# A change to a kernel

A Trainium2 kernel in raw Bass. Each change is traced through the code before it is run; then its result is given, and at the end why.

## The inputs

From the reference program:

~~~python
D_MODEL = 1024
BATCH = 1
SEQ = 128
DEPTH = 1
DEC_BATCH = 1
DEC_SEQ = 512
PAST_LEN = 128
GRID_W = 64
CONV_WIDTH = D_MODEL // 2
DN_HEADS = 4
DN_DK = (D_MODEL // 2) // DN_HEADS
DN_DV = (D_MODEL // 2) // DN_HEADS
DN_KEY = DN_HEADS * DN_DK
DN_VAL = DN_HEADS * DN_DV
CHUNK = 64
D_FF = 2816
N_MOD = 9
EPS = 1e-6
PROJ_DIM = 3 * CONV_WIDTH + 2 * DN_KEY + 2 * DN_VAL + 4 * DN_HEADS
SPLITS = [CONV_WIDTH, 2 * CONV_WIDTH, 3 * CONV_WIDTH,
          3 * CONV_WIDTH + 2 * DN_KEY + DN_VAL,
          3 * CONV_WIDTH + 2 * DN_KEY + 2 * DN_VAL]
kernel_name = "hybrid_conv_gdn_macaron_diffusion_step"
_drawn_inputs = setup_inputs
def setup_inputs(seed: int = 0) -> dict:
    key = jax.random.key(seed)
    ks = jax.random.split(key, 24)
    nrm = lambda k, shape, s: jax.random.normal(k, shape, jnp.float32) * s
    gain = lambda k, shape: 1.0 + 0.02 * jax.random.normal(k, shape, jnp.float32)
    dt = jnp.exp(jax.random.uniform(ks[15], (DEPTH, 2, DN_HEADS), jnp.float32,
                                    np.log(1e-3), np.log(1e-1)))
    return {
        "x_prompt": nrm(ks[0], (BATCH, SEQ, D_MODEL), 1.0),
        "x_sample": nrm(ks[1], (DEC_BATCH, DEC_SEQ, D_MODEL), 1.0),
        "state_dn_fwd": nrm(ks[2], (DEC_BATCH, DEPTH, DN_HEADS, DN_DK, DN_DV), 1.0),
        "state_dn_bwd": nrm(ks[3], (DEC_BATCH, DEPTH, DN_HEADS, DN_DK, DN_DV), 1.0),
        "c": nrm(ks[4], (DEC_BATCH, D_MODEL), 1.0),
        "c_ctx": nrm(ks[5], (D_MODEL,), 1.0),
        "w_ada": nrm(ks[6], (DEPTH, D_MODEL, N_MOD * D_MODEL), 0.5 * D_MODEL ** -0.5),
        "b_ada": nrm(ks[7], (DEPTH, N_MOD * D_MODEL), 0.02),
        "norm_ffn1": gain(ks[8], (DEPTH, D_MODEL)),
        "w_ffn1_in": nrm(ks[9], (DEPTH, D_MODEL, 2 * D_FF), D_MODEL ** -0.5),
        "w_ffn1_out": nrm(ks[10], (DEPTH, D_FF, D_MODEL), D_FF ** -0.5),
        "norm_mix": gain(ks[11], (DEPTH, D_MODEL)),
        "w_mix_in": nrm(ks[12], (DEPTH, D_MODEL, PROJ_DIM), D_MODEL ** -0.5),
        "conv_w": nrm(ks[13], (DEPTH, 3, CONV_WIDTH), 3 ** -0.5),
        "dn_conv_w": nrm(ks[14], (DEPTH, 3, 2 * DN_KEY + DN_VAL), 3 ** -0.5),
        "dn_a_log": jnp.log(jax.random.uniform(ks[16], (DEPTH, 2, DN_HEADS), jnp.float32, 1.0, 16.0)),
        "dn_dt_bias": dt + jnp.log(-jnp.expm1(-dt)),
        "dn_norm": gain(ks[17], (DEPTH, DN_DV)),
        "w_mix_out": nrm(ks[18], (DEPTH, CONV_WIDTH + DN_VAL, D_MODEL), (CONV_WIDTH + DN_VAL) ** -0.5),
        "norm_ffn2": gain(ks[19], (DEPTH, D_MODEL)),
        "w_ffn2_in": nrm(ks[20], (DEPTH, D_MODEL, 2 * D_FF), D_MODEL ** -0.5),
        "w_ffn2_out": nrm(ks[21], (DEPTH, D_FF, D_MODEL), D_FF ** -0.5),
        "norm_final": gain(ks[22], (D_MODEL,)),
    }
def setup_inputs(seed=0):
    import zlib
    import numpy as np
    out = dict(_drawn_inputs(seed))
    spreads = {}
    factors = {'state_dn_bwd': 2.887,
     'norm_ffn1': 8.0,
     'dn_norm': 64.0,
     'norm_ffn2': 21.738,
     'norm_final': 7.935}
    for name, (base, spread) in spreads.items():
        noise = np.random.default_rng([zlib.crc32(name.encode()), seed]).standard_normal(out[name].shape)
        drawn = base * np.exp(spread * noise) if base else spread * noise
        out[name] = __import__('jax').numpy.asarray(drawn.astype(out[name].dtype))
    for name, factor in factors.items():
        out[name] = (out[name] * factor).astype(out[name].dtype)
    return out
~~~

## The kernel

This version passes the check below. Parts that the changes do not touch are left out, as marked.

~~~python
from contextlib import ExitStack
import numpy as np
import concourse.bass as bass
from concourse import mybir
F32 = mybir.dt.float32
F32R = mybir.dt.float32r
BF16 = mybir.dt.bfloat16
ALU = mybir.AluOpType
ACT = mybir.ActivationFunctionType
P = 128
D = 1024
KD = D // P
# ... lines 13 to 24 left out
HEADS = 4
# ... lines 26 to 30 left out
BS = 16
# ... lines 32 to 34 left out
GROUPS_DN = 2 * NC
HPL = BPC * (BS * P + BS)
# ... lines 37 to 43 left out
U_MI = U_F1O + 3 * KD
U_MO = U_MI + 28
# ... lines 46 to 51 left out
A_MI = A_F1O + KD
A_MO = A_MI + 28
# ... lines 54 to 63 left out
def constants():
# ... lines 65 to 82 left out
    out[:, C_SUB:C_ROW] = (np.eye(BS) - np.triu(np.ones((BS, BS)), 1)).reshape(1, -1)
    return out
def hybrid_layer(nc, x_prompt, x_sample, state_f, state_b, c, c_ctx, w_ada, b_ada, norm1, w1i, w1o, norm_mix,
# ... lines 86 to 88 left out
    with ctx:
        sem = lambda name: ctx.enter_context(nc.semaphore(name))
        place = {"at": 16512}
        def sb(name, shape, dt, at=None):
            size = int(np.prod(shape[1:])) * (2 if dt == BF16 else 4)
            if at is None:
                at = place["at"]
                place["at"] += (size + 31) // 32 * 32
            return nc.alloc_sbuf_tensor_at(name, shape, dt, offset=at)
        x = sb("x", [P, KD, T], F32)
        at_h = place["at"]
        h_hi = sb("h_hi", [P, KD, T + 2], F32R)
# ... lines 101 to 106 stand in the diff
        at_wlo = place["at"]
        w_lo = sb("w_lo", [P, 2, KD * P], F32R)
        at_sa = place["at"]
# ... lines 110 to 112 left out
        at_ssq = place["at"]
# ... lines 114 to 124 left out
        ones_t = ones[:, 0:1].to_broadcast([P, P])
# ... lines 126 to 149 left out
        B = 4 * T
# ... lines 151 to 169 left out
        sel = sb("sel", [P, 2, 4, HEADS * BS], F32, at=at_g + 36 * B + 4096)
# ... lines 171 to 185 left out
        DT = per("DT")
        Erow, LTp, QKp, qgp = per("Erow"), per("LTp"), per("QKp"), per("qgp")
        spots = [at_g + 20 * B + 2048 * i for i in range(2)]
# ... lines 189 to 195 stand in the diff
        spots = [at_g + 40 * B + 2048 * i for i in range(4)] + [at_h + 2048 * i for i in range(18)] + \
                [at_g + 8 * B + 2048, at_g + 8 * B + 4096, at_g + 40 * B + 8192, at_g + 8 * B]
        one = lambda name: sb(name, [P, HEADS, P], F32, at=spots.pop(0))
# ... lines 199 to 208 left out
        W = per("W")
# ... lines 210 to 212 left out
        d_lt = nc.dram_tensor("d_lt", [(NC + 1) // 2, 2 * HEADS * HPL], F32).ap()
        d_qk, d_qg, d_ke = keep("d_qk", P * CW), keep("d_qg", P * CW), keep("d_ke", P * CW)
        d_sel = nc.dram_tensor("d_sel", [(NC + 1) // 2, 2 * 4 * P * HEADS * BS], F32).ap()
# ... lines 216 to 218 left out
        def view(t, dims):
            return bass.AP(tensor=t.tensor, offset=t.offset, ap=dims)
# ... lines 221 to 260 left out
        PART = (slice(0, TH), slice(TH, T))
        PARTW = (slice(0, TH), slice(TH, T + 2))
# ... lines 263 to 269 left out
        pk_in, solved = sem("pk_in"), sem("solved")
        in_s = in_x[3:5]
        w_in = [sem(f"w_in{s}") for s in range(2)]
        hi_ready, lo_ready, mm_done = sem("hi_ready"), sem("lo_ready"), sem("mm_done")
# ... lines 274 to 289 left out
        def seq(engine):
            count = [0]
            def link(instruction):
                count[0] += 1
                instruction.then_inc(dve_step, 1)
                engine.wait_ge(dve_step, count[0])
# ... lines 296 to 298 left out
        k_mm, u_read, kk_rdy = sem("k_mm"), sem("u_read"), sem("kk_rdy")
# ... lines 300 to 313 left out
        in_sel, st_sel, SEL_ST = pair("in_sel"), sem("st_sel"), 16 * 8
# ... lines 315 to 352 left out
            c0 = chunk(n, d)
            return d == 0 if c0 == 0 or chunk(n, 0) == chunk(n, 1) else n < (c0 if d else NC - c0)
# ... lines 355 to 361 stand in the diff
                        src[64 * d + m * odd:64 * d + m * odd + m, :, :])
            high = d if part == 2 else 1 - d
            return (view(d_sel[b, part * size + 2 * high * BS * BS:], [[BS * BS, 2], [4 * BS * BS, m // 2], [1, BS * BS]]),
                    src[64 * d + high:64 * d + 2 * m:2, :, :])
        block = ctx.enter_context(nc.Block())
        @block.sync
        def _(sp):
            for t in range(NC):
                src = x_prompt[0] if t == 0 else x_sample[0, (t - 1) * P:t * P, :]
                sp.dma_start(xin[:, t, :], src).then_inc(in_x[t], 16)
            def load_w(u, slot, src, kt, wait=True):
                if wait:
                    sp.wait_ge(lo_ready, u - 1)
                sp.dma_start(w_raw[:, slot, 0:kt * P].rearrange("p (k f) -> p k f", k=kt),
                             src).then_inc(w_in[slot], 16)
# ... lines 377 to 398 left out
            for u in range(2):
                load_w(u, u, w_in_v[0][:, :, u * FF:u * FF + P], KD, wait=False)
# ... lines 401 to 455 left out
            def prep_store(g):
# ... lines 457 to 464 left out
                sp.dma_start(view(d_qk[n, d], [[CW, P], [1, CW]]), QKp[d][:, :, :]).then_inc(st_qk[d], 16)
                if i > 0:
                    sp.wait_ge(qg_rdy[d], i)
# ... lines 468 to 481 stand in the diff
                for part in (0, 2) if b == 0 else range(4):
                    for d in range(2):
                        dst, src = solved_part(b, part, d)
                        sp.dma_start(dst, src).then_inc(st_sel, 16)
            def load_sel(n):
                if n > 1:
                    sp.wait_ge(*q_rdy(n - 2, 1))
                sp.wait_ge(st_sel, SEL_ST * (n // 2 + 1))
                for half in range(2):
                    sp.dma_start(sel[:, n % 2, 2 * half:2 * half + 2, :].rearrange("p a (h c) -> p (a h) c", c=BS),
                                 view(d_sel[n // 2, (2 * half * HEADS * chunks_of(n // 2) + n % 2) * P * BS:],
                                      [[BS, P], [chunks_of(n // 2) * P * BS, 2 * HEADS], [1, BS]])
# ... lines 494 to 499 left out
            for n in range(28):
                col = strip_col(n)
                load_w(U_MI + n, n % 2, w_mi_v[:, :, col:col + P], KD)
                if n == 1:
                    sp.wait_ge(mm_done, U_MI)
# ... lines 505 to 509 left out
                    sp.dma_start(sub["mask"][:, :, :], consts[:, C_SUB:C_SUB + BS * BS].rearrange(
                        "p (a b) -> p a b", a=BS)).then_inc(in_tri, 16)
                    sp.dma_start(gsm["adt"][:, 0:8], a_log.rearrange("a b h -> a (b h)").to_broadcast([P, 8])
                                 ).then_inc(in_tri, 16)
                    sp.dma_start(gsm["adt"][:, 8:16], dt_bias.rearrange("a b h -> a (b h)").to_broadcast([P, 8])
                                 ).then_inc(in_tri, 16)
                g = n - PREP0 - 4
                if 0 <= g < GROUPS_DN:
                    prep_store(g)
                if g == 5:
# ... lines 520 to 530 stand in the diff
                                 ).then_inc(in_lev, 16)
# ... lines 532 to 541 stand in the diff
                    sp.wait_ge(w_mm[d], n - 1)
                sp.wait_ge(st_qk[d], 16 * (3 * NC - 2))
                sp.dma_start(ke[d][:, :, :], view(d_ke[n, d], [[CW, P], [1, CW]])).then_inc(in_ke[d], 16)
            def load_o(n, d):
# ... lines 546 to 548 left out
                sp.dma_start(QK[d][:, :, :], view(d_qk[n, d], [[CW, P], [1, CW]])).then_inc(in_qk[d], 16)
                if n > 0:
                    sp.dma_start(qg[d][:, :, :], view(d_qg[n, d], [[CW, P], [1, CW]])).then_inc(in_qk[d], 16)
# ... lines 552 to 554 left out
            for d in range(2):
                load_ke(1, d)
            sp.wait_ge(tok_tr, 10)
# ... lines 558 to 565 stand in the diff
                load_o(n + 1, 0)
                if n + 2 < NC:
# ... lines 568 to 573 stand in the diff
                for b in range(2):
                    load_w(U_F2I + 2 * i + b, b, w_in_v[1][:, :, bass.ds(P * i + b * FF, P)], KD)
            sp.wait_ge(mm_done, U_F2I)
            load_pair(1, S0[1], 0, pair_cols(NP[1]))
            with sp.Fori(2, NP[1]) as i:
                for b in range(2):
                    load_w(U_F2I + 2 * i + b, b, w_in_v[1][:, :, bass.ds(P * i + b * FF, P)], KD)
            load_pairs(1)
            for b, (k0, k1) in enumerate(KO):
                load_w(U_F2O + 3 * KD + b, b % 2, w_out_v[1][:, k0:k1, P * (KD - 1):P * KD], k1 - k0)
# ... lines 584 to 589 left out
        def _(pe):
            def unit(u, slot, kt, hi, lo, a_slot, start=True, stop=True, k0=0, h_wait=None, wide=True,
                     between=lambda k: None):
                to, part = (accw, PARTW) if wide else (acc, PART)
                pe.wait_ge(lo_ready, u + 1)
# ... lines 595 to 606 left out
            def acc_wait(a_half, slot):
                if not (isinstance(a_half, int) and a_half == 0):
                    pe.wait_ge(acc_free[slot], a_half)
# ... lines 610 to 682 left out
            def first_pair():
# ... lines 684 to 689 left out
                for b in range(2):
                    pe.wait_ge(lo_ready, b + 1)
# ... lines 692 to 714 left out
            def swiglu_in(i, u0, a0, after=(lambda: None, lambda: None)):
                for b in range(2):
                    acc_wait(a0 // 2 + i, b)
# ... lines 718 to 737 left out
            def seven(f, s, q):
                X, Y, Z, W = xyzw[q]
# ... lines 740 to 742 left out
                if early:
                    acc_wait(A_OUT[f] // 2 - 2 + (1 if first else 2), 0)
# ... lines 745 to 751 left out
                if early:
                    acc_wait(A_OUT[f] // 2 - 2 + (1 if first else 2), 1)
# ... lines 754 to 786 left out
            def swiglu_out(u0, a0, g0, g_hi, g_lo, before=lambda j: None, after=lambda j: None, upto=KD):
                for j in range(upto):
                    s = j % 2
                    before(j)
                    acc_wait(a0 // 2 + j // 2, s)
# ... lines 792 to 890 left out
            def first_levels(k):
                if k == 2:
                    level_tr(0, 0)
                if k == 5:
                    acc_wait(A_MO // 2, 0)
                    turn_r(0, 0)
            acc_wait(A_MI // 2, 0)
            unit(U_MI, 0, KD, h_hi, h_lo, 0, h_wait=lambda k: (h_rdy, KD + k + 1))
            sum_squares(1)
            acc_wait(A_MI // 2, 1)
            unit(U_MI + 1, 1, KD, h_hi, h_lo, 1)
            spread(1)
            for n in range(2, 28):
                if n == 2:
                    unit(U_MI + n, 0, KD, h_hi, h_lo, 2)
                else:
                    acc_wait(A_MI // 2 + n // 2, n % 2)
# ... lines 908 to 1000 left out
            def o_spread(i):
# ... lines 1002 to 1008 left out
                for h in range(HEADS):
                    last = pe.transpose(hs(ps[4 + i % 3], h), rc[:, HEADS * i + h:HEADS * i + h + 1].to_broadcast([P, P]),
# ... lines 1011 to 1013 left out
            for n in range(-1, NC):
# ... lines 1015 to 1021 left out
                if n == NC - 1:
                    o_squares(0)
                    for d in range(2):
                        for half in range(2):
                            o_product(n, d, half)
# ... lines 1027 to 1033 stand in the diff
                    turn_r(nx, 0)
                    s_product(n, 1)
                    level_x(nx, 1)
                    o_product(n, 0, 0)
                if more:
# ... lines 1039 to 1043 left out
                        tokens(3)
                    turn_r(nx, 1)
                    if n >= 0:
# ... lines 1047 to 1052 stand in the diff
                    level_tr(nx, 2)
                    if n >= 0:
                        o_product(n, 1, 1)
                    if nx < NC - 1:
                        level_x(nx + 1, 0)
            def pair_tile(k, wait=None, units=(0, 1)):
# ... lines 1059 to 1061 left out
                for s in units:
                    wh, wl = (w[:, s, k * P:k * P + P] for w in (w_hi, w_lo))
                    for n, (w, m) in enumerate(((wh, hi), (wh, lo), (wl, hi))):
# ... lines 1065 to 1069 left out
            def mix_out(j):
                s = 2 if j == 2 else j % 2
                pe.wait_ge(lo_ready, U_MO + j + 1)
# ... lines 1073 to 1081 left out
            pe.wait_ge(lo_ready, U_MO + 2)
# ... lines 1083 to 1097 left out
            for j in range(2, KD):
                if j > 2:
                    acc_wait(A_MO // 2 + j // 2, j % 2)
                mix_out(j)
            acc_wait(A_F2I // 2, 0)
            unit(U_F2I, 0, KD, h_hi, h_lo, 0, h_wait=lambda k: (h_rdy, 2 * KD + k + 1))
            sum_squares(2)
            acc_wait(A_F2I // 2, 1)
            unit(U_F2I + 1, 1, KD, h_hi, h_lo, 1, between=lambda k: spread(2) if k == 3 else None)
            unit(U_F2I + 2, 0, KD, h_hi, h_lo, 2)
            acc_wait(A_F2I // 2 + 1, 1)
# ... lines 1109 to 1122 left out
            def part(u, slot, to, t0, t1, k0, k1, start, stop):
                pe.wait_ge(lo_ready, u + 1)
# ... lines 1125 to 1136 left out
            acc_wait(A_F2O // 2 + 3, 1)
# ... lines 1138 to 1140 left out
            acc_wait(A_F2O // 2 + 4, 0)
# ... lines 1142 to 1152 left out
        def _(act):
# ... lines 1154 to 1240 left out
            def part_hi(f, i, v, src):
                if i < 4:
                    act.wait_ge(*tsum(f, i))
                nc.scalar.activation(v[0][:, :, :], src, ACT.Copy).then_inc(vhi, 1)
# ... lines 1245 to 1259 left out
            def operand_hi(s, p, w, src):
                nc.scalar.activation(w[0][:, :], src, ACT.Copy).then_inc(oh_rdy, 1)
# ... lines 1262 to 1277 left out
            def seven(f, s, q, prep=True, before_c11=lambda: None):
                X, Y, Z, W = xyzw[q]
# ... lines 1280 to 1286 left out
                nc.scalar.activation(p1, X, ACT.Copy).then_inc(act_ev, 1)
# ... lines 1288 to 1299 left out
                nc.scalar.activation(c11, X, ACT.Silu).then_inc(act_ev, 1)
# ... lines 1301 to 1395 left out
            def tok(t):
                act.wait_ge(tok_tr, 2 * t + 1)
                if t == 0:
                    act.wait_ge(st_lt, 16 * NC)
                    for d in range(2):
                        act.wait_ge(st_qk[d], 16 * (3 * NC - 2))
                nc.scalar.activation(ktok[:, t, :], ps[4 if t < 2 else 1][:, :], ACT.Copy).then_inc(tok_evA, 1)
# ... lines 1403 to 1421 left out
            for n in range(28):
# ... lines 1423 to 1439 left out
                if n == 25:
                    act.wait_ge(solved, 1)
                    for part in (1, 3):
                        for d in range(2):
                            dst, src = solved_part(0, part, d)
                            act.dma_start(dst, src).then_inc(st_sel, 16)
# ... lines 1446 to 1507 left out
            def w_out(n):
                act.wait_ge(rc_rdy, 2 * n + 2)
                for d in range(2):
                    p0 = 64 * (1 - d)
                    if n > 0:
                        act.wait_ge(v_mm[d], n)
                    nc.scalar.activation(flat(W[d])[p0:p0 + 64], flat(rc_of(n, 1))[p0:p0 + 64], ACT.Copy).then_inc(wc_rdy, 1)
# ... lines 1515 to 1527 left out
            for n in range(-1, NC):
                nx = n + 1
                if n < NC - 1:
# ... lines 1531 to 1557 left out
                    if n == 3:
                        act.wait_ge(st_sel, 3 * SEL_ST)
# ... lines 1560 to 1576 left out
            act.wait_ge(w_in[0], 16 * ((U_MO + 2) // 2) + 16)
# ... lines 1578 to 1658 left out
        def _(dve):
            link = seq(dve)
            def split_lo(u, slot, kt):
                dve.wait_ge(hi_ready, u + 1)
                nc.vector.tensor_tensor(w_lo[:, slot, 0:kt * P], w_raw[:, slot, 0:kt * P],
                                        w_hi[:, slot, 0:kt * P].bitcast(F32), ALU.subtract).then_inc(lo_ready, 1)
# ... lines 1665 to 1674 left out
            def ada_cols(n, base, blocks):
# ... lines 1676 to 1678 left out
                for b in range(blocks):
                    src = adat[:, b * P:b * P + P].rearrange("p (g i) -> p g i", i=32)
# ... lines 1681 to 1692 left out
            def add_squares(m, k, t0=0, t1=T):
                dve.wait_ge(sq_rdy, NC + KD * (m - 1) + k + 1)
                src = (sa, pn)[k % 2][:, t0:t1]
                if k == 0:
                    nc.vector.tensor_copy(ssq[:, :], src).then_inc(ssq_rdy, 1)
                else:
                    dve.wait_ge(ssq_rdy, KD * (m - 1) + k)
                    nc.vector.tensor_tensor(ssq[:, t0:t1], ssq[:, t0:t1], src, ALU.add).then_inc(ssq_rdy, 1)
# ... lines 1701 to 1746 left out
            def normed(f, k):
                if k > 1:
                    dve.wait_ge(*hf_rdy(f, k - 2))
                nc.vector.tensor_tensor(xn[k % 2][:, :], x[:, k, :], rinv[:, 0:T], ALU.mult).then_inc(vsum, 1)
# ... lines 1751 to 1756 left out
            def unit_scaled(f, i, a_slot):
                dve.wait_ge(mm_done, U_IN[f] + i + 1)
                half = a_slot % 2
# ... lines 1760 to 1768 left out
            def part_lo(f, i, v, src):
                dve.wait_ge(*th_rdy(f, i))
                nc.vector.tensor_tensor(v[1][:, :, :], src, v[0][:, :, :].bitcast(F32), ALU.subtract).then_inc(vlo, 1)
            def sums_of(f, s, q, free):
# ... lines 1773 to 1776 left out
                nc.vector.tensor_tensor(S1[2][:, :], rb[:, 0:HW4], rb[:, HW4:], ALU.add).then_inc(sum_rdy, 1)
# ... lines 1778 to 1786 left out
            def operand_lo(s, p, w, src):
                dve.wait_ge(oh_rdy, 7 * s + (p + 1))
                nc.vector.tensor_tensor(w[1][:, :], src, w[0][:, :].bitcast(F32), ALU.subtract).then_inc(op_rdy, 1)
            def gate_pair(f, s):
# ... lines 1791 to 1795 left out
                nc.vector.tensor_tensor(dst, sa[:, 0:T], pn[:, 0:T], ALU.mult).then_inc(gp_rdy, 1)
            def seven(f, s, q, prep=True, before_c21=lambda: None):
                X, Y, Z, W = xyzw[q]
                raw = raw_of(f, s, q)
                first = isinstance(s, int) and s == S0[f]
                if not first:
                    dve.wait_ge(pr_done, 7 * s)
                    nc.vector.tensor_tensor(c12, u2, xyzw[1 - q][3], ALU.add).then_inc(dve_ev, 1)
# ... lines 1804 to 1813 left out
                nc.vector.tensor_tensor(u2, p1, Y, ALU.add).then_inc(dve_ev, 1)
# ... lines 1815 to 1819 left out
                nc.vector.tensor_tensor(u3, u2, Z, ALU.add).then_inc(dve_ev, 1)
# ... lines 1821 to 1826 left out
                nc.vector.tensor_tensor(c22, u3, W, ALU.add).then_inc(dve_ev, 1)
# ... lines 1828 to 1835 left out
                nc.vector.tensor_tensor(c21, u2, Z, ALU.add).then_inc(dve_ev, 1)
# ... lines 1837 to 1843 left out
            def strassen(f):
# ... lines 1845 to 1888 left out
                nc.vector.tensor_tensor(c12, u2, xyzw[1][3], ALU.add).then_inc(dve_ev, 1)
# ... lines 1890 to 1914 left out
            def column_sum(n):
# ... lines 1916 to 1918 left out
                for i in range(2):
# ... lines 1920 to 1923 left out
                    nc.vector.scalar_tensor_tensor(out=to[:, i, :], in0=raw_at(n)[:, :], scalar=silu_c[:, k, i:i + 1],
                                                   in1=to[:, i, :], op0=ALU.mult, op1=ALU.add).then_inc(ac_rdy, 1)
# ... lines 1926 to 1998 left out
            def gates_first():
# ... lines 2000 to 2010 left out
                for d in range(2):
                    nc.vector.tensor_scalar(G["t3"][:, d], ab4[:, 2 * d + 1], -1.0, None, ALU.mult).then_inc(ab_ev, 1)
# ... lines 2013 to 2036 left out
            def prepare(i, d):
# ... lines 2038 to 2050 left out
                nc.vector.tensor_tensor(flat(QKp[d]), ps[7][:, :], flat(DT[d]), ALU.mult).then_inc(qk_rdy[d], 1)
                if d == 1 and i % 2 == 0:
                    for e in range(2):
                        dve.wait_ge(lt_rdy[e], i + 1)
                    if i == 0:
                        nc.vector.tensor_tensor(flat(LTp[1]), flat(LTp[1]), flat(LTp[0]), ALU.add).then_inc(ls_rdy, 1)
                    else:
                        for e in range(2):
                            nc.vector.tensor_tensor(flat(LTp[e]), flat(LTp[e]), flat(LTp[3 - e]), ALU.add).then_inc(ls_rdy, 1)
            def sub_start(b):
                dve.wait_ge(pk_in, 64 * (b + 1))
                if b == 0:
                    dve.wait_ge(in_tri, TRI_IN)
                u, neg, mask = (sub[n] for n in ("u", "n", "mask"))
                xs = x_of[b]
                half = P // 2
                nc.vector.tensor_tensor(neg[0:half, :, :], u[0:half, :, :], mask[0:half, :, :], ALU.mult)
                nc.vector.tensor_tensor(neg[half:P, :, :], u[half:P, :, :].rearrange("p a b -> p b a"),
                                        mask[half:P, :, :], ALU.mult).then_inc(u_read, 1)
                link(nc.vector.tensor_scalar(xs[:, :, :], mask[:, :, :], 0.0, None, ALU.max))
            def sub_rows(j1, j0, b=0):
                neg, xs, tmp = sub["n"], x_of[b], sub["tmp"]
                for j in range(j1, j0 - 1, -1):
                    w = BS - 1 - j
                    link(nc.vector.tensor_tensor(
# ... lines 2076 to 2085 stand in the diff
                if t == 0:
                    dve.wait_ge(st_lt, 16 * NC)
                    for d in range(2):
                        dve.wait_ge(st_qk[d], 16 * (3 * NC - 2))
                nc.vector.tensor_copy(vtok[:, t, :], ps[5][:, :]).then_inc(tok_evB, 1)
            flat = lambda t: t[:, :, :].rearrange("p h j -> p (h j)")
            def update(n, m):
                dve.wait_ge(tr_mm, 3 * n + m + 1)
                for i, (dst, rdy) in enumerate(((re_of(n, m), re_rdy), (rc_of(n, m), rc_rdy))):
# ... lines 2095 to 2098 left out
                    nc.vector.scalar_tensor_tensor(out=flat(dst), in0=ps[7][:, :], scalar=rows[:, 2 * m + i:2 * m + i + 1],
                                                   in1=flat(dst), op0=ALU.mult, op1=ALU.add).then_inc(rdy, 1)
            def rows_add(n):
                dve.wait_ge(rc_rdy, 2 * n + 1)
                for i, dst in enumerate((re_of(n, 1), rc_of(n, 1))):
                    dve.wait_ge(eq_rdy, 2 * n + i + 1)
                    nc.vector.scalar_tensor_tensor(out=flat(dst), in0=flat(Rc[0]), scalar=rows[:, 3 - i:4 - i],
                                                   in1=flat(dst), op0=ALU.mult, op1=ALU.add).then_inc(e_rdy, 1)
            for n in range(28):
# ... lines 2108 to 2111 left out
                if n == 6:
                    dve.wait_ge(in_tri, TRI_IN)
                    nc.vector.tensor_copy(negb[:, :, :], negf[:, :, :])
                    link(nc.vector.tensor_copy(identb[:, :], ident[:, :]))
                if n == 9:
                    gates_first()
                if 0 <= n - PREP0 - 2 < GROUPS_DN:
# ... lines 2119 to 2121 left out
                if n == 8:
                    dve.wait_ge(ab_mm, 1)
                    for b in range(2):
                        last = nc.vector.tensor_tensor(abt[:, PARTW[b]], ps[4 + b][0:2 * NAB, 0:TH + 2 * b],
                                                       rinv[0:2 * NAB, PARTW[b]], ALU.mult)
                    link(last)
                    for g, t0, t1 in GROUPS:
                        last = nc.vector.tensor_scalar(abt[:, t0:t1], abt[:, t0:t1], abt[:, T + g:T + g + 1], None, ALU.add)
                    last.then_inc(ab_ev, 1)
                if 9 <= n <= PREP0:
                    for t in range(2 * (n - 9), min(2 * (n - 9) + 2, NC)):
                        kt = qkv[:, 4:8, t * P:t * P + P]
# ... lines 2134 to 2150 stand in the diff
                elif n <= 12:
                    dve.wait_ge(pb_rdy, n)
                elif n > Z_0:
# ... lines 2154 to 2159 left out
                if n == 0:
                    split_lo(U_MI + 3, 1, KD)
                elif 1 < n < 26:
                    split_lo(U_MI + n + 2, n % 2, KD)
# ... lines 2164 to 2167 left out
                elif n % 3 == 1:
# ... lines 2169 to 2176 left out
                    for w in (0, 2):
                        for t0, t1, far in ((0, TP, 1), (TP, T, GRID_W)):
                            o = slice(t0 + far, t1) if w == 0 else slice(t0, t1 - far)
                            i = slice(t0, t1 - far) if w == 0 else slice(t0 + far, t1)
                            ins = nc.vector.scalar_tensor_tensor(out=cv[:, o], in0=uu[:, i], scalar=tap[w],
                                                                 in1=cv[:, o], op0=ALU.mult, op1=ALU.add)
                        link(ins)
# ... lines 2184 to 2192 left out
                if n == 20:
                    sub_start(0)
                    sub_rows(BS - 2, 9)
                if n == 21:
                    sub_rows(8, 3)
                if n == 23:
# ... lines 2199 to 2212 stand in the diff
            def o_add(i):
                c0 = ODONE[i]
                dve.wait_ge(osq_rdy, i + 1)
                if i == 0:
                    dve.wait_ge(oq_rdy, HEADS)
                nc.vector.tensor_tensor(osq[i % 3][:, :, :], osq[i % 3][:, :, :], qkv[:, 0:4, c0 * P:c0 * P + P], ALU.add
                                        ).then_inc(oq_rdy, 1)
            def w_add(n):
                dve.wait_ge(tr_mm, 3 * n + 3)
                dve.wait_ge(re_rdy, 2 * n + 2)
                for d in range(2):
                    p0 = 64 * d
                    if n > 0:
                        dve.wait_ge(v_mm[d], n)
                    nc.vector.tensor_tensor(flat(W[d])[p0:p0 + 64], flat(re_of(n, 1))[p0:p0 + 64], ps[7][p0:p0 + 64, :], ALU.add
                                            ).then_inc(wa_rdy, 1)
            def new_v(n, d):
# ... lines 2230 to 2232 left out
                beta4 = G["beta"][:, d, chunk(n, d), :].rearrange("p (h a) -> p h a", a=1).to_broadcast([P, HEADS, P])
                nc.vector.tensor_tensor(VN[d][:, :, :], b3(bank[d][1]), beta4, ALU.mult).then_inc(vn_rdy[d], 1)
# ... lines 2235 to 2249 left out
            def o_out(n, d):
# ... lines 2251 to 2254 left out
                nc.vector.tensor_tensor(dst, dst, b3(bank[d][2]), ALU.add).then_inc(o_read[d], 1)
            dve.wait_ge(in_lev, LEV_IN)
            for n in range(-1, NC):
# ... lines 2258 to 2261 left out
                if n == NC - 1:
                    o_add(1)
                    split_lo(U_MO + 1, 1, KD)
                if more:
# ... lines 2266 to 2268 left out
                        for d in range(2):
                            new_state(n, d)
                    if n >= 0:
# ... lines 2272 to 2287 stand in the diff
                    o_add(2)
# ... lines 2289 to 2307 stand in the diff
                nc.vector.tensor_tensor(yo_lo[:, :, c0 * P:c0 * P + P], ot[:, :, c0 * P:c0 * P + P],
                                        yo_hi[:, :, c0 * P:c0 * P + P].bitcast(F32), ALU.subtract).then_inc(yl_rdy, 1)
            def o_scale(i):
# ... lines 2311 to 2315 left out
                nc.vector.tensor_tensor(oc, oc, b3(ps[4 + i % 3]), ALU.mult).then_inc(on_rdy, 1)
# ... lines 2317 to 2319 left out
            for i in range(EARLY, NC):
# ... lines 2321 to 2323 left out
                last = nc.vector.tensor_tensor(oc, oc, zs[:, :, c0 * P:c0 * P + P], ALU.mult)
            link(last)
            dve.wait_ge(hi_ready, U_MO + 3)
            nc.vector.tensor_tensor(w3_lo[:, :], w_raw[:, 0, :], w3_hi[:, :].bitcast(F32), ALU.subtract
                                    ).then_inc(lo_ready, 1)
# ... lines 2329 to 2384 left out
            def scale_row(i, t):
                dve.wait_ge(r_rdy, 7 + i)
                dve.wait_ge(y_ev, KD + 2 * i)
                nc.vector.tensor_scalar(yo[:, t, :], yo[:, t, :], rfin[:, t:t + 1], None, ALU.mult).then_inc(y_fin, 1)
# ... lines 2389 to 2404 left out
        def _(pool):
            G = gsm
            bc = lambda t, d, c0: t[:, d, c0, :].rearrange("p (h a) -> p h a", a=1).to_broadcast([P, HEADS, P])
            rep = lambda m: m.rearrange("p (a j) -> p a j", a=1).to_broadcast([P, HEADS, P])
            def decayed_qk(n, d):
# ... lines 2410 to 2413 left out
                    pool.wait_ge(st_qk[d], 16 * (3 * n - 2))
                nc.gpsimd.tensor_tensor(qgp[d][:, :, :], qkv[:, 0:4, c0 * P:c0 * P + P], Erow[d][:, :, :], ALU.mult)
                nc.gpsimd.tensor_tensor(kep[d][:, :, :], qkv[:, 4:8, c0 * P:c0 * P + P], Erow[d][:, :, :], ALU.mult
                                        ).then_inc(qg_rdy[d], 1)
            for g in range(2, GROUPS_DN):
                decayed_qk(*divmod(g, 2))
            pool.wait_ge(in_lev, LEV_IN)
            blk4 = blk[:, :].rearrange("p (a b c) -> p a b c", a=1, b=BPC).to_broadcast([P, HEADS, BPC, BS])
            def expand(dst, n, i):
                src = sel[:, n % 2, i, :].rearrange("p (h a c) -> p h a c", h=HEADS, a=1)
                return nc.gpsimd.tensor_tensor(dst[:, :, :].rearrange("p h (b c) -> p h b c", c=BS),
                                               src.to_broadcast([P, HEADS, BPC, BS]), blk4, ALU.mult)
            def mask(n, m):
# ... lines 2427 to 2431 left out
                nc.gpsimd.tensor_tensor(NT[i % 2][:, :, :], LT[:, :, :], rep(lev[:, m, :]), ALU.mult).then_inc(lev_rdy, 1)
            def keys(n):
# ... lines 2434 to 2438 left out
                for d in range(2):
# ... lines 2440 to 2442 left out
                    nc.gpsimd.tensor_tensor(kg[d][:, :, :], kt, bc(G["kgs"], d, chunk(n, d)), ALU.mult
                                            ).then_inc(kg_rdy[d], 1)
            for n in range(NC):
                if n == 0:
                    pool.wait_ge(ls_rdy, NC)
                    mask(0, 0)
# ... lines 2449 to 2451 left out
                expand(Tc0, n, 0).then_inc(lev_rdy, 1)
                if n > 0:
# ... lines 2454 to 2459 stand in the diff
                if n > 0:
                    pool.wait_ge(tt_mm, 2 * n - 1)
# ... lines 2462 to 2469 left out
                mask(n, 1)
                mask(n, 2)
# ... lines 2472 to 2478 left out
            for i in range(EARLY):
                oc = ot[:, :, ODONE[i] * P:ODONE[i] * P + P]
                pool.wait_ge(osq_rdy, i + 1)
                nc.gpsimd.tensor_tensor(oc, oc, zs[:, :, ODONE[i] * P:ODONE[i] * P + P], ALU.mult).then_inc(oz_rdy, 1)
# ... lines 2483 to 2502 left out
~~~

## The check

Each version is built for the chip and then run in the instruction-level simulator with its race detector on. The run must end, and the outputs must be finite and agree with the reference within bounds. A version can fail by a data race, a semaphore race, a deadlock, NaN or inf, wrong values, a read of memory that it has not written, or a refusal by the build. The simulator fills memory that was never written with NaN and refuses most reads of bytes that still belong to an earlier tile. The race detector takes semaphore waits and drains, with what follows from them, as order. Queue order serves between TensorE's matmuls and transposes, except in the row-tile case below; on another engine it does not order a compute instruction's write after an earlier compute instruction's read, whatever the distance. It also counts as data races, when nothing orders them, two engines on one PSUM bank and 32-partition quadrant, reads included; two matmuls from different row tiles of one tiling mode into one bank and quadrant; and two Pool instructions in which different Q7 cores both read or both write the same 16 partitions, the cores being counted from each operand's start partition. A wait on an engine's compute instruction covers its earlier compute instructions. Most reads of SBUF or PSUM bytes last written under another tensor's name are refused, padding included.

## Change 1, to the kernel above

~~~diff
--- before.py
+++ after.py
@@ -101,6 +101,7 @@
         h_lo = sb("h_lo", [P, KD, T + 2], F32R)
         at_g = place["at"]
         place["at"] += 2 * 4 * KF * T
+        at_wraw = place["at"]
         w_raw = sb("w_raw", [P, 2, KD * P], F32)
         at_whi = place["at"]
         w_hi = sb("w_hi", [P, 2, KD * P], F32R)
@@ -189,7 +190,11 @@
         kep = per("kep")
         sub = {name: sb("sub_" + name, [P, BS, BS], F32, at=at_g + 32 * B + 1024 * i)
                for i, name in enumerate(("u", "n", "x", "xt", "tmp", "mask"))}
-        x_of = (sub["x"], sb("sub_x1", [P, BS, BS], F32, at=at_ssq + 1024), sb("sub_x2", [P, BS, BS], F32, at=at_ssq))
+        xx = sb("sub_xx", [P, 2, BS, BS], F32, at=at_ssq)
+        neg2, tmp2 = (sb(n, [P, 2, BS, BS], F32, at=at_wraw + 2048 * i) for i, n in enumerate(("sub_n2", "sub_tmp2")))
+        u_of = (sub["u"], sub["u"], sb("sub_u2", [P, BS, BS], F32, at=at_g + 36 * B + 8192))
+        x_of = (sub["x"], xx[:, 0, :, :], xx[:, 1, :, :])
+        xt_of = (sub["xt"], sub["xt"], sub["u"])
         early = [at_g + 32 * B + 6144, at_g + 32 * B + 8192, at_g + 36 * B + 6144, at_g + 36 * B + 8192]
         Tc0, NTa, LT, Rc0 = (sb(n, [P, HEADS, P], F32, at=at) for n, at in zip(("Tc0", "NTa", "LT", "Rc0"), early))
         LTp += [sb(f"LTk{d}", [P, HEADS, P], F32, at=early[d]) for d in range(2)]
@@ -355,7 +360,7 @@
         ODONE, EARLY = (0, 3, 2, 4, 1), 3
         def solved_part(b, part, d):
             m, size = 16 * chunks_of(b), P * HEADS * BS * chunks_of(b)
-            src = x_of[b] if (part == 0) == (d == 1) else sub["xt"]
+            src = x_of[b] if (part == 0) == (d == 1) else xt_of[b]
             if part < 2:
                 odd = d if part == 0 else 1 - d
                 return (view(d_sel[b, part * size + odd * BS * BS:], [[2 * BS * BS, m], [1, BS * BS]]),
@@ -468,14 +473,14 @@
                     sp.dma_start(view(d_qg[n, d], [[CW, P], [1, CW]]), qgp[d][:, :, :]).then_inc(st_qk[d], 16)
                     sp.dma_start(view(d_ke[n, d], [[CW, P], [1, CW]]), kep[d][:, :, :]).then_inc(st_qk[d], 16)
             def pack(b):
-                if b > 0:
-                    sp.wait_ge(u_read, b)
+                if b == 1:
+                    sp.wait_ge(u_read, 1)
                 sp.wait_ge(st_lt, 16 * (3, NC, NC)[b])
                 m = 16 * chunks_of(b)
                 for d in range(2):
                     for odd in range(2):
                         p0 = 64 * d + m * odd
-                        sp.dma_start(sub["u"][p0:p0 + m, :, :], view(d_lt[b, odd * (BS * P + BS):], [
+                        sp.dma_start(u_of[b][p0:p0 + m, :, :], view(d_lt[b, odd * (BS * P + BS):], [
                             [2 * (BS * P + BS), m], [P, BS], [1, BS]])).then_inc(pk_in, 16)
             def unpack(b):
                 sp.wait_ge(solved, b + 1)
@@ -520,11 +525,11 @@
                     pack(0)
                 if g == 9:
                     pack(1)
+                    pack(2)
                 if n == 27:
                     unpack(0)
                     load_lt(0)
                     load_sel(0)
-                    pack(2)
                 if n == 18:
                     sp.wait_ge(qn_rdy, NC)
                     sp.dma_start(lev[:, :, :], consts[:, C_LEV:C_LEV + LEVELS * P].rearrange("p (a b) -> p a b", b=P)
@@ -532,10 +537,7 @@
                     sp.dma_start(blk[:, :], consts[:, C_BLK:C_BLK + P]).then_inc(in_lev, 16)
                     sp.dma_start(rows[:, :], consts[:, C_ROW:C_ROW + 8]).then_inc(in_lev, 16)
             w_mo_v = w_mo[0].rearrange("(k p) f -> p k f", p=P)
-            for j in range(2):
-                load_w(U_MO + j, j % 2, w_mo_v[:, :, P * j:P * j + P], KD)
             load_sel(1)
-            unpack(1)
             sp.wait_ge(mm_done, U_MO)
             def load_ke(n, d):
                 if n > 1:
@@ -558,8 +560,10 @@
             for d, state in enumerate((state_f, state_b)):
                 sp.dma_start(Sc[d][:, :, :], state[0, 0].rearrange("h k v -> k h v")).then_inc(in_s[d], 16)
             for n in range(NC - 1):
-                if n == 2:
-                    unpack(2)
+                if n == 0:
+                    unpack(1)
+                    for j in range(2):
+                        load_w(U_MO + j, j % 2, w_mo_v[:, :, P * j:P * j + P], KD)
                 if n + 2 < NC:
                     load_sel(n + 2)
                     load_lt(n + 2)
@@ -568,6 +572,8 @@
                     for d in range(2):
                         load_ke(n + 2, d)
                 load_o(n + 1, 1)
+                if n == 0:
+                    unpack(2)
             for j in range(2, KD):
                 load_w(U_MO + j, j % 2, w_mo_v[:, :, P * j:P * j + P], KD)
             with sp.Fori(0, 2) as i:
@@ -1027,7 +1033,6 @@
                     o_squares(1)
                 if n < 0:
                     tokens(2)
-                    acc_wait(A_MO // 2, 1)
                 elif more:
                     level_tr(nx, 0)
                     s_product(n, 0)
@@ -1047,6 +1052,7 @@
                         w_product(nx, 1, s_of(nx, 1))
                     else:
                         tokens(4)
+                        acc_wait(A_MO // 2, 1)
                     level_x(nx, 2)
                     if n >= 0:
                         o_product(n, 1, 0)
@@ -2076,10 +2082,29 @@
                         tmp[:, 0:w, 0:w], neg[:, j:j + 1, j + 1:BS].to_broadcast([P, w, w]),
                         xs[:, j + 1:BS, j + 1:BS].rearrange("p k i -> p i k"), ALU.mult))
                     link(nc.vector.tensor_reduce(xs[:, j, j + 1:BS], tmp[:, 0:w, 0:w], mybir.AxisListType.X, ALU.add))
+            def both_start():
+                dve.wait_ge(pk_in, 64 * 3)
+                dve.wait_ge(lo_ready, U_MI + 27)
+                mask, half = sub["mask"], P // 2
+                for i in range(2):
+                    u = u_of[i + 1]
+                    nc.vector.tensor_tensor(neg2[0:half, i, :, :], u[0:half, :, :], mask[0:half, :, :], ALU.mult)
+                    last = nc.vector.tensor_tensor(neg2[half:P, i, :, :], u[half:P, :, :].rearrange("p a b -> p b a"),
+                                                   mask[half:P, :, :], ALU.mult)
+                last.then_inc(u_read, 1)
+                nc.vector.tensor_scalar(xx[:, 0, :, :], mask[:, :, :], 0.0, None, ALU.max)
+                link(nc.vector.tensor_scalar(xx[:, 1, :, :], mask[:, :, :], 0.0, None, ALU.max))
+            def both_rows(j1, j0):
+                for j in range(j1, j0 - 1, -1):
+                    w = BS - 1 - j
+                    link(nc.vector.tensor_tensor(
+                        tmp2[:, :, 0:w, 0:w], neg2[:, :, j:j + 1, j + 1:BS].to_broadcast([P, 2, w, w]),
+                        xx[:, :, j + 1:BS, j + 1:BS].rearrange("p b k i -> p b i k"), ALU.mult))
+                    link(nc.vector.tensor_reduce(xx[:, :, j, j + 1:BS], tmp2[:, :, 0:w, 0:w], mybir.AxisListType.X, ALU.add))
             def sub_end(b=0):
-                if b > 0:
-                    dve.wait_ge(st_sel, b * SEL_ST)
-                nc.vector.tensor_copy(sub["xt"][:, :, :], x_of[b][:, :, :].rearrange("p a b -> p b a")
+                if b == 1:
+                    dve.wait_ge(st_sel, SEL_ST)
+                nc.vector.tensor_copy(xt_of[b][:, :, :], x_of[b][:, :, :].rearrange("p a b -> p b a")
                                       ).then_inc(solved, 1)
             def tok(t):
                 dve.wait_ge(tok_tr, 2 * t + 2)
@@ -2134,17 +2159,12 @@
                         dve.wait_ge(k_mm, t + 1)
                         nc.vector.tensor_tensor(kt, kt, ps[4 + t % 2][:, :].rearrange("p (h j) -> p h j", h=HEADS), ALU.mult
                                                 ).then_inc(qn_rdy, 1)
-                if n == 26:
-                    tok(0)
                 if n == 27:
                     dve.wait_ge(in_lev, LEV_IN)
                     update(0, 0)
                     tok(1)
-                    sub_rows(1, 0, 1)
-                    sub_end(1)
+                    both_rows(2, 2)
                     rows_add(0)
-                    sub_start(2)
-                    sub_rows(BS - 2, 11, 2)
                 dve.wait_ge(mm_done, U_MI + n + 1)
                 if n == 0:
                     dve.wait_ge(r_rdy, 4)
@@ -2199,14 +2219,13 @@
                     sub_rows(2, 0)
                     sub_end()
                 if n == 24:
-                    sub_start(1)
-                    sub_rows(BS - 2, 9, 1)
+                    both_start()
+                    both_rows(BS - 2, 9)
                 if n == 25:
-                    sub_rows(8, 4, 1)
+                    tok(0)
+                    both_rows(8, 5)
                 if n == 26:
-                    sub_rows(3, 2, 1)
-                if n == 27:
-                    sub_rows(10, 8, 2)
+                    both_rows(4, 3)
             bank = [[ps[4 * d + i] for i in range(4)] for d in range(2)]
             b3 = lambda t: t[:, :].rearrange("p (h j) -> p h j", h=HEADS)
             s_of = lambda n, d: {0: None, 1: Sc[d], 2: Sa[d], 3: Sc[d], 4: Sa[d]}[n]
@@ -2272,16 +2291,13 @@
                         rows_add(nx)
                     if n < 0:
                         tok(2)
-                        sub_rows(7, 7, 2)
                     update(nx, 1)
                     if n < 0:
                         tok(3)
-                        sub_rows(6, 6, 2)
+                        both_rows(1, 1)
                     else:
                         for d in range(2):
                             v_less(nx, d)
-                        if n < 2:
-                            sub_rows((4, 1)[n], (3, 1)[n], 2)
                 if n > 0 and not o_first(n, 0):
                     o_out(n, 0)
                 if n == NC - 1:
@@ -2289,19 +2305,16 @@
                 if more:
                     if n < 0:
                         tok(4)
+                        both_rows(0, 0)
                     w_add(nx)
                     if n < 0:
-                        sub_rows(5, 5, 2)
+                        sub_end(1)
+                        sub_end(2)
                     if n == 3:
                         split_lo(U_MO, 0, KD)
                         o_add(0)
                 if n > 0 and not o_first(n, 1):
                     o_out(n, 1)
-                if n == 0:
-                    sub_rows(2, 2, 2)
-                if n == 1:
-                    sub_rows(0, 0, 2)
-                    sub_end(2)
             def o_low(i):
                 c0 = ODONE[i]
                 dve.wait_ge(yh_rdy, 4 + i + 1)
@@ -2454,6 +2467,8 @@
                     mask(n, 0)
                 if n > 0:
                     pool.wait_ge(tr_mm, 3 * n - 2)
+                if n == 0:
+                    pool.wait_ge(u_read, 2)
                 expand(Rc0, n, 1).then_inc(lev_rdy, 1)
                 if n == 0:
                     pool.wait_ge(y_rdy, 4)
~~~

### Trace

1. The diff, in order.
 - `at_wraw` is recorded before `w_raw`.
 - `xx` [P,2,16,16] is placed at `at_ssq`. `neg2` and `tmp2` go at `at_wraw` +0 and +2048. `sub_u2` goes at `at_g + 36 * B + 8192`. The selectors `u_of` and `xt_of` are added, with `xt_of[2] = sub["u"]`, and `x_of` is redefined.
 - `solved_part` takes `xt_of[b]`. `pack` writes `u_of[b]` and waits on `u_read` only for b=1.
 - `pack(2)` moves to g == 9. The loads of `U_MO` and `U_MO + 1` and both unpacks move into the SP loop trip n=0.
 - On PE, `acc_wait(A_MO // 2, 1)` moves after `tokens(4)`.
 - On DVE, `both_start`/`both_rows` solve b=1 and b=2 together, and `tok(0)` moves to n == 25. `sub_end(1)` and `sub_end(2)` follow `w_add(0)`.
 - Pool waits `u_read` >= 2 before `expand(Rc0, 0, 1)`.

2. Placement of `neg2`/`tmp2`. One slot of `w_raw` is KD*P*4 = 4096 bytes. `neg2` takes 0..2047 and `tmp2` 2048..4095, so both lie in slot 0. Is slot 0 still being read as weights? Its last user in the mixer is `U_MI + 26`. `split_lo(U_MI + n + 2, ...)` at n=24 handles it, after its `hi_ready` wait, and raises `lo_ready` to U_MI+27. `both_start` waits for exactly that. Slot 0 is free.

3. The next writer of slot 0 is `load_w(U_MO, 0, ...)`, now after `unpack(1)` on SP. That waits `solved` >= 2, raised by `sub_end(1)`, which follows `both_rows(0, 0)` and its links. A wait on a DVE instruction covers the earlier ones, so this closes. The ACT line that splits `U_MO` is left out; the printed DVE split of it comes only at n == 3.

4. Row schedule. The calls are (14..9), (8..5), (4,3), (2), (1), (0), so all fifteen rows run once, in falling order. At j=14, w=1: `neg2[:, :, 14:15, 15:16]` is [P,2,1,1]. At j=0, w=15: the product is [P,2,15,15] inside `tmp2`, and the reduce writes `xx[:, :, 0, 1:16]`, [P,2,15]. The shapes agree and every step is linked. The unlinked write of `xx[:, 0]` is covered by the link on `xx[:, 1]`.

5. Semaphore counts. `pk_in` takes 4 DMAs of 16 per pack, so three packs give 192 = `64 * 3`. Could `pack(2)` disturb the wait for 64? It is issued after `pack(1)`, which waited on `u_read` >= 1, raised after `sub_start(0)` passed its wait. `st_sel` rises by 128 per b. `load_sel(2)` waits 256 after `unpack(1)`, and `unpack(2)` is issued later. `load_sel(4)` waits 384. These agree.

6. Overwriting of `sub_u2`. `Rc0` has the same start. Pool writes it after `u_read` >= 2, which is `sub_start(0)` plus the last `tensor_tensor` of `both_start`. The early write is closed by that wait.

7. Who writes `sub_u2` before it is read? Only `pack(2)`:
 `sp.dma_start(u_of[b][p0:p0 + m, :, :], ...)` with `m = 16 * chunks_of(b)` and `p0 = 64 * d + m * odd`.
 For b=0 and b=1, two chunks each, m=32: starts 0, 32, 64, 96 cover all 128 partitions.
 T is 640, so NC=5, and `(NC + 1) // 2` = 3 packs hold chunks 0-1, 2-3 and 4. The definition of `chunks_of` is left out, so its value at b=2 is checked against the data. `d_lt` holds 2*HEADS*BPC = 64 blocks per b, 32 per chunk. The two DMAs of one d take `m` blocks each at stride 2. One chunk has 32 blocks, so m=16. m=32 would also fetch the blocks of a chunk 5 that does not exist.

8. With m=16, d=0 writes partitions 0..15 and 16..31; d=1 writes 64..79 and 80..95. Partitions 32..63 and 96..127 of `sub_u2` receive nothing. The name is new in this diff, and no memset or other write of it is among the added lines.

9. What does `both_start` read? For i=1, `u = u_of[2]`, the operand `u[0:half, :, :]` is partitions 0..63 and `u[half:P, :, :]` is 64..127. Both take 64 partitions, 32 of them unfilled in each. Before the change `pack(2)` wrote into `sub["u"]`, whose other partitions still held `pack(1)` data under the same name, so the full-height read was allowed. A separate tensor loses that cover. The bytes at `36 * B + 8192` are either never written or last written under another name; the read is refused either way.

10. Remaining places. `xt_of[2] = sub["u"]` is written by `sub_end(2)` after the linked rows, hence after DVE's own reads of `u`. `sub_end(1)` waits `st_sel` >= 128 before rewriting `xt`. The two users of `xx` on SP come after `solved` 2 and 3. The PE wait now stands after `tokens(3)`, `turn_r(nx, 1)` and `tokens(4)`; token evacuations use banks 1 and 5 and `update` reads bank 7. The accumulator map is left out, so nothing more is claimed. `unpack(1)` on SP needs DVE to pass `w_add(0)`; the SP loads before it include the chunk 0 and state data, and no printed line makes a cycle.

11. Weighing. The read of unfilled partitions of `sub_u2` occurs on every schedule, at DVE n == 24, before the moved scan work. The hidden ACT split and the PE bank question are only possibilities and come later. The forecast is a refused read in the first `tensor_tensor` of `both_start` for i=1.

Verdict before the run: it reads memory that it has not written, or goes out of bounds (chance of passing: 4 in 100).

### Result

The version read memory that it had not written, or went out of bounds.

~~~text
RuntimeError: Attempt to read data for sbuf tensor sub_u2_142 (id: 99) accessed memory that's potentially conflicting with
  - ss_95 (line 97, 
~~~

## Trying a fix

Steps 7 to 9 found this: the message's `sub_u2_142` is `u_of[2]`, and the bytes beyond its packed rows were last written as `ss_95`, the cut line's other tensor. `both_start` must read only packed partitions and still define every row of `neg2`.

~~~diff
--- before.py
+++ after.py
@@ -2088,8 +2088,13 @@
                 mask, half = sub["mask"], P // 2
                 for i in range(2):
-                    u = u_of[i + 1]
-                    nc.vector.tensor_tensor(neg2[0:half, i, :, :], u[0:half, :, :], mask[0:half, :, :], ALU.mult)
-                    last = nc.vector.tensor_tensor(neg2[half:P, i, :, :], u[half:P, :, :].rearrange("p a b -> p b a"),
-                                                   mask[half:P, :, :], ALU.mult)
+                    u, q = u_of[i + 1], 32 * chunks_of(i + 1)
+                    if q < half:
+                        for p0 in (0, half):
+                            nc.vector.tensor_scalar(neg2[p0 + q:p0 + half, i, :, :], mask[p0 + q:p0 + half, :, :],
+                                                    0.0, None, ALU.mult)
+                    nc.vector.tensor_tensor(neg2[0:q, i, :, :], u[0:q, :, :], mask[0:q, :, :], ALU.mult)
+                    last = nc.vector.tensor_tensor(neg2[half:half + q, i, :, :],
+                                                   u[half:half + q, :, :].rearrange("p a b -> p b a"),
+                                                   mask[half:half + q, :, :], ALU.mult)
                 last.then_inc(u_read, 1)
                 nc.vector.tensor_scalar(xx[:, 0, :, :], mask[:, :, :], 0.0, None, ALU.max)
~~~

For b=2 the reads shrink to partitions 0..31 and 64..95, which `pack(2)` fills. The other 64 partitions of `neg2[:, 1]` become zero, so the full-height rows stay finite, and `solved_part` never stores them. `u_read` still rises once, and the final link covers the added writes. The main risk is the moved `U_MO` load: a left-out ACT wait for it ahead of the token copies would close a deadlock. Bank and slot reuse by the moved `tok(0)` is a smaller risk. Chance of passing: 66 in 100.

The patched version passed the check.

The run confirms that the reads of `sub_u2` were the refused ones; the patched version was not run on a chip. The patch cures the refused read: the rows shrink to those that `pack(2)` fills. Stored results stay the same. It adds two DVE instructions and gives up no part of the change. That the refused bytes lie beyond the packed rows is inferred, and the value of `chunks_of(2)` rests on a left-out line.

## Why change 1 failed

The rule comes from the check's text: most reads of SBUF or PSUM bytes last written under another tensor's name are refused.

Before the change `pack(2)` reused `sub["u"]`. `pack(1)` had filled that tensor over its full height under the same name, so the short batch could be read at full height.

DVE lanes are independent, and `solved_part` with m = 16 stores only from partitions 0–31 and 64–95. By the code a chip would discard the stale lanes, so only the checker objects.

The trace in hindsight. The forecast of the trace was right. Steps 7 to 9 decided it. `chunks_of` is left out; step 7 inferred its value from the five chunks, and the patched version, which takes its row count from `chunks_of(i + 1)`, fits that.

Step 10's "token evacuations use banks 1 and 5" holds for the `tokens(3)` and `tokens(4)` that it names, but is false as a general statement: the ACT line is `ps[4 if t < 2 else 1]`, so ACT reads bank 4 for `tok(0)` and `tok(1)`. Banks 1 and 5 are the pair only for t from 2 to 4.

Step 9 left open "never written or last written under another name"; the message settles the second. The doubts on the ACT split of `U_MO` (step 3) and the accumulator banks (step 10) rested on left-out lines. The patched version keeps those orders and passes the simulator.

To carry over. When a reused buffer is split into a separate tensor, compare the partitions its own writes fill, for the short last batch too, with those each full-height read covers. The old tensor may have been covered by an earlier batch's data.
